# A change to a kernel

A Trainium2 kernel in Tile for eight cores. Each change is traced through the code before it is run; then its result is given, and at the end why.

## The inputs

From the reference program:

~~~python
D_MODEL = 1024
BATCH = 1
SEQ = 1024
DEPTH = 2
N_A_LAYERS = DEPTH // 2
N_B_LAYERS = DEPTH - N_A_LAYERS
MLSTM_HEADS = 8
MLSTM_QK_DIM = D_MODEL // 2 // MLSTM_HEADS
MLSTM_V_DIM = D_MODEL // MLSTM_HEADS
MLSTM_CHUNK = 64
MLSTM_SPLITS = [MLSTM_HEADS * MLSTM_QK_DIM, MLSTM_HEADS * MLSTM_QK_DIM, MLSTM_HEADS * MLSTM_V_DIM,
                MLSTM_HEADS * MLSTM_V_DIM, MLSTM_HEADS, MLSTM_HEADS]
MLSTM_IN = sum(MLSTM_SPLITS)
FOX_HEADS = 16
FOX_HEAD_DIM = D_MODEL // FOX_HEADS
FOX_BLOCK = 128
D_FF = 2816
CONV_WIDTH = 3
EPS = 1e-6
kernel_name = 'hybrid_mlstm_fox_yoco_trunk'
_drawn_inputs = setup_float32
def setup_float32(seed: int = 0) -> dict:
    key = jax.random.key(0)
    ks = jax.random.split(key, 24)
    D, H = D_MODEL, MLSTM_HEADS
    f32 = jnp.float32
    def nrm(k, shape, scale):
        return jax.random.normal(k, shape, f32) * scale
    def gain(k, shape):
        return 1.0 + 0.05 * jax.random.normal(k, shape, f32)
    x = jax.random.normal(ks[0], (BATCH, SEQ, D), f32)
    norm_mix_pre = gain(ks[1], (DEPTH, D))
    norm_mix_post = gain(ks[2], (DEPTH, D))
    norm_ffn_pre = gain(ks[3], (DEPTH, D))
    norm_ffn_post = gain(ks[4], (DEPTH, D))
    mlstm_w_in = nrm(ks[5], (N_A_LAYERS, D, MLSTM_IN), D ** -0.5)
    mlstm_b_gate = jnp.concatenate([
        nrm(ks[6], (N_A_LAYERS, H), 0.1),
        jax.random.uniform(ks[7], (N_A_LAYERS, H), f32, minval=3.0, maxval=6.0)], axis=-1)
    mlstm_norm = gain(ks[8], (N_A_LAYERS, H * MLSTM_V_DIM))
    mlstm_w_out = nrm(ks[9], (N_A_LAYERS, H * MLSTM_V_DIM, D), (H * MLSTM_V_DIM) ** -0.5)
    kv_norm = gain(ks[10], (D,))
    kv_w = nrm(ks[11], (D, 2 * D + FOX_HEADS), D ** -0.5)
    kv_b_f = jax.random.uniform(ks[12], (FOX_HEADS,), f32, minval=1.0, maxval=6.0)
    fox_w_qg = nrm(ks[13], (N_B_LAYERS, D, 2 * D), D ** -0.5)
    fox_w_out = nrm(ks[14], (N_B_LAYERS, D, D), D ** -0.5)
    ffn_w_up = nrm(ks[15], (DEPTH, D, 2 * D_FF), D ** -0.5)
    ffn_conv_w = nrm(ks[16], (DEPTH, CONV_WIDTH, 2 * D_FF), CONV_WIDTH ** -0.5)
    ffn_conv_b = nrm(ks[17], (DEPTH, 2 * D_FF), 0.02)
    ffn_w_down = nrm(ks[18], (DEPTH, D_FF, D), D_FF ** -0.5)
    return {'x': x, 'norm_mix_pre': norm_mix_pre, 'norm_mix_post': norm_mix_post,
            'norm_ffn_pre': norm_ffn_pre, 'norm_ffn_post': norm_ffn_post,
            'mlstm_w_in': mlstm_w_in, 'mlstm_b_gate': mlstm_b_gate, 'mlstm_norm': mlstm_norm,
            'mlstm_w_out': mlstm_w_out, 'kv_norm': kv_norm, 'kv_w': kv_w, 'kv_b_f': kv_b_f,
            'fox_w_qg': fox_w_qg, 'fox_w_out': fox_w_out, 'ffn_w_up': ffn_w_up,
            'ffn_conv_w': ffn_conv_w, 'ffn_conv_b': ffn_conv_b, 'ffn_w_down': ffn_w_down}
def setup_float32(seed=0):
    import zlib
    import numpy as np
    out = dict(_drawn_inputs(seed))
    spreads = {}
    factors = {}
    for name, (base, spread) in spreads.items():
        noise = np.random.default_rng([zlib.crc32(name.encode()), seed]).standard_normal(out[name].shape)
        drawn = base * np.exp(spread * noise) if base else spread * noise
        out[name] = __import__('jax').numpy.asarray(drawn.astype(out[name].dtype))
    for name, factor in factors.items():
        out[name] = (out[name] * factor).astype(out[name].dtype)
    return out
def setup_inputs():
    return {k: jnp.asarray(v).astype(jnp.bfloat16) for k, v in setup_float32(0).items()}
~~~

## The kernel

This version passes the check below. Parts that the changes do not touch are left out, as marked.

~~~python
from contextlib import ExitStack
from concourse import bass, mybir
from concourse.replica_groups import get_cc_xor_peer_info
F32 = mybir.dt.float32
BF = mybir.dt.bfloat16
ACT = mybir.ActivationFunctionType
ALU = mybir.AluOpType
AX = mybir.AxisListType
G8 = [list(range(8))]
EPS = 1e-6
D = 1024
NEG = -1.0e30
SEGS = ((0, 304), (304, 304), (608, 272), (880, 144))
NCH = 11
# ... lines 15 to 17 left out
def kernel(tc, ins, outs):
    nc = tc.nc
    pid = nc.partition_id()
    V, A, P, T, Y = nc.vector, nc.scalar, nc.gpsimd, nc.tensor, nc.sync
    sync_dep = mybir.DependencyInfo(mybir.DependencyClass.Sync, mybir.DependencyReason.DATA)
    with ExitStack() as es:
        cst = es.enter_context(tc.sbuf_pool(name="cst", bufs=1))
        wts = es.enter_context(tc.sbuf_pool(name="wts", bufs=1))
# ... lines 26 to 29 left out
        sml = es.enter_context(tc.sbuf_pool(name="sml", bufs=2))
        es.enter_context(tc.manual_schedule())
        mmp = es.enter_context(tc.psum_pool(name="mmp", bufs=1))
        tpp = es.enter_context(tc.psum_pool(name="tpp", bufs=2))
        turn_of = {"mm": 0, "lo": 0, "hi": 0}
        def mm_tile(name, k=None):
# ... lines 36 to 38 left out
            return mmp.tile([128, 1024], F32, name=f"{name}_{k}", offset=4096 * (k % 3))
        def bank(name, which):
            k = turn_of[which]
            turn_of[which] += 1
            return mmp.tile([128, 512], F32, name=f"{name}_{which}{k}", offset=2048 * (k % 3 + (3 if which == "hi" else 0)))
        def tp_tile(shape, dt, name):
            return tpp.tile(shape, dt, name=name, tag="tp")
        def rtile(shape, dt, name, off):
            return reg.tile(shape, dt, name=name, tag=name, offset=off)
        def r2tile(shape, dt, name, off):
            return rg2.tile(shape, dt, name=name, tag=name, offset=off)
        def after(inst, *deps):
            for d in deps:
                if d is not None:
                    tc.add_manual_dep(inst.ins, d.ins.name, sync_dep, reason="dma_gate")
            return inst
        A.preload_act_table_set("natural_log_exp_and_others")
        x_sb = cst.tile([128, D], BF, name="x_sb")
        Y.dma_start(out=x_sb[:], in_=ins["x"][0])
        nrow = cst.tile([40, 128], BF, name="nrow")
        A.dma_start(out=nrow[0:16, :], in_=ins["norm_mix_pre"].rearrange("l (k p) -> (l k) p", p=128))
# ... lines 60 to 62 left out
        A.dma_start(out=wg[:], in_=w_in[:, :, 3072:3088])
        bgb = cst.tile([128, 16], BF, name="bgb")
        A.dma_start(out=bgb[:], in_=ins["mlstm_b_gate"][0:1, :].partition_broadcast(128))
        Y.dma_start(out=win[:, :, 0:64], in_=w_in[:, :, bass.ds(pid * 64, 64)])
        Y.dma_start(out=win[:, :, 64:128], in_=w_in[:, :, bass.ds(pid * 64 + 512, 64)])
        Y.dma_start(out=win[:, :, 128:256], in_=w_in[:, :, bass.ds(pid * 128 + 1024, 128)])
        Y.dma_start(out=nrow[16:32, :], in_=ins["norm_ffn_pre"].rearrange("l (k p) -> (l k) p", p=128))
        Y.dma_start(out=nrow[32:40, :], in_=ins["kv_norm"].rearrange("(k p) -> k p", p=128))
        mnw = cst.tile([128, 128], BF, name="mnw")
        Y.dma_start(out=mnw[:], in_=ins["mlstm_norm"][0:1, :].partition_broadcast(128))
# ... lines 73 to 76 left out
        idb = cst.tile([128, 128], BF, name="idb")
# ... lines 78 to 91 left out
        def junk():
            return tmp.tile([128, 512], BF, name="jk", tag="jk", bufs=1)
        def warm(n):
            w = mmp.tile([128, 512], F32, name="warm", offset=10240)
            for _ in range(n):
                T.matmul(w[:], idb[:], x_sb[:, 0:512], start=True, stop=True)
        def stats(proj, wb, name, xres=None):
            st = sml.tile([128, 3, 5], F32, name="st")
            V.memset(st[:, :, 4:5], 0.0)
            V.memset(st[:, 0, 4:5], EPS)
            yw = act.tile([128, D], BF, name=name + "yw", tag="yw")
            ys = {}
            def y_sq(q):
                n = SEGS[q][1]
                A.activation(junk()[:, 0:n], ys[q], ACT.Square, scale=1.0 / 32, accum_out=st[:, 0, q : q + 1])
            def y_w(q):
                sl = slice(SEGS[q][0], sum(SEGS[q]))
                V.tensor_tensor(yw[:, sl], ys[q], wb[:, sl], ALU.mult)
            def yw_sq(q):
                c, n = SEGS[q]
                if xres is not None:
                    A.activation(junk()[:, 0:n], yw[:, c : c + n], ACT.Square, scale=1.0 / 32, accum_out=st[:, 1, q : q + 1])
            def yw_x(q):
                c, n = SEGS[q]
                if xres is not None:
                    jv = tmp.tile([128, 320], BF, name="jv", tag="jv", bufs=1)
                    V.tensor_tensor_reduce(jv[:, 0:n], yw[:, c : c + n], xres[:, c : c + n], 2.0 / D, 0.0, ALU.mult, ALU.add, st[:, 2, q : q + 1])
            for q in range(4):
                ys[q] = proj(q)
                if q < 3:
                    y_sq(q)
                    y_w(q)
                    if q:
                        yw_sq(q - 1)
                    if q < 2:
                        yw_x(q)
            y_w(3)
            yw_sq(2)
            y_sq(3)
            yw_x(2)
            yw_sq(3)
            yw_x(3)
            sm = sml.tile([128, 3], F32, name="sm")
            k = 3 if xres is not None else 1
            V.tensor_reduce(sm[:, 0:k], st[:, 0:k, :], AX.X, ALU.add)
            return yw, sm
        def turned(xb, dB, yw=None, dA=None):
            hps = [tp_tile([128, 4, 128], F32, "hps") for _ in range(2)]
            for kt in range(8):
                sl = slice(kt * 128, kt * 128 + 128)
                o = hps[kt // 4][:, kt % 4, :]
                T.matmul(o, xb[:, sl], dB[:], start=True, stop=yw is None)
# ... lines 144 to 156 stand in the diff
            V.tensor_scalar(t1[:], s1[:], 0.0, EPS, ALU.max, ALU.add)
            r2 = rstd(t1[:], "r2")
            dB = diag(r2[:], "dB")
            dA = diag(r[:], "dA", r2[:])
            return r, yw, s1, turned(xb, dB, yw, dA)
        def update(r, yw, xres, name):
            x1 = xres if name != "a" else act.tile([128, D], F32, name=name + "x", tag="xr")
            x1b = act.tile([128, D], BF, name=name + "xb", tag="xb")
            V.scalar_tensor_tensor(x1[:], yw[:], r[:], xres[:], ALU.mult, ALU.add)
            A.copy(x1b[:], x1[:])
            return x1, x1b
        mixA = cst.tile([128, 8, 128], BF, name="mixA")
        hal = act.tile([128, 9, 16], BF, name="hal")
        V.memset(hal[:, 0:1, :], 0.0)
        def enter_layer(*more):
            blk = ExitStack()
            halls = [rtile([128, 8, 256], BF, f"hall{p}", p * 4096) for p in range(4)]
            cc = blk.enter_context(
                tc.collective(replica_groups=G8, shared_outs=[*(h[:] for h in halls), mixA[:], hal[:, 1:9, :], *more], sems=6 + len(more))
            )
            return blk, cc, halls
        own = []
        def gather(hps, wcol, cc, halls):
            srcs = [r2tile([128, 256], BF, f"hs{p}", 512 * p) for p in range(4)]
            own.append(srcs)
            if wcol is None:
                for p in range(2):
                    A.copy(srcs[p][:], hps[0][:, 2 * p : 2 * p + 2, :])
                    V.tensor_copy(srcs[2 + p][:], hps[1][:, 2 * p : 2 * p + 2, :])
            else:
                for p in range(2):
                    for q in range(2):
                        kt = 2 * p + q
                        A.activation(
                            srcs[p][:, q * 128 : q * 128 + 128], hps[0][:, kt, :], ACT.Copy, scale=ncol[:, wcol + kt : wcol + kt + 1]
                        )
                    V.tensor_tensor(
                        srcs[2 + p][:].rearrange("p (k t) -> p k t", k=2),
                        hps[1][:, 2 * p : 2 * p + 2, :],
                        ncol[:, wcol + 4 + 2 * p : wcol + 6 + 2 * p].unsqueeze(2).broadcast_to([128, 2, 128]),
                        ALU.mult,
                    )
            def send(*ps):
                incs = [cc.remote_dma_broadcast_einops(halls[p][:], srcs[p][:], remote_sem=cc.sems[p], repeat="R p f -> S p R f") for p in ps]
                for p, n in zip(ps, incs):
                    cc.wait_inc(cc.sems[p], n, acquire=[halls[p][:]])
            return halls, send
        def hrhs(halls, kt, hf):
            o = (kt % 2) * 128
            return halls[kt // 2][:, 4 * hf : 4 * hf + 4, o : o + 128]
        def hlhs(halls, kt, r):
            o = (kt % 2) * 128
            return halls[kt // 2][:, r, o : o + 128]
        def a2a(src, cc):
            n = cc.remote_dma_broadcast_einops(mixA[:], src, remote_sem=cc.sems[4], rearrange="R p S f -> S p R f")
            cc.wait_inc(cc.sems[4], n, acquire=[mixA[:]])
        def out_proj(mixA, wo, then=None):
# ... lines 214 to 222 left out
        def log_sigmoid(z, n, name, out=None):
            az = sml.tile([128, n], F32, name=name + "az")
            V.scalar_tensor_tensor(az[:], z, -1.0, z, ALU.mult, ALU.min)
            e = sml.tile([128, n], F32, name=name + "e")
            A.activation(e[:], az[:], ACT.Exp)
            A.activation(e[:], e[:], ACT.Ln, bias=ones[:, 0:1])
            lf = sml.tile([128, n], F32, name=name + "lf")
            V.scalar_tensor_tensor(lf[:] if out is None else out, z, 0.0, e[:], ALU.min, ALU.subtract)
            return lf
        def cumsum(lf, nh, name):
            n = nh * 8
            cs = tp_tile([128, 2 * n], F32, name + "cs")
            T.matmul(cs[:, 0:n], utri[:], lf, start=True, stop=True)
            T.matmul(cs[:, n : 2 * n], ones[:], lf, start=True, stop=True)
            inc = sml.tile([128, nh, 9], F32, name=name + "inc")
            V.memset(inc[:, :, 0:1], 0.0)
            for h in range(nh):
                V.tensor_tensor_scan(inc[:, h, 1:9], ones[:, 0:8], cs[:, n + 8 * h : n + 8 * h + 8], 0.0, ALU.mult, ALU.add)
            F = sml.tile([128, nh, 8], F32, name=name + "F")
            V.tensor_tensor(F[:], cs[:, 0:n].rearrange("p (h b) -> p h b", b=8), inc[:, :, 0:8], ALU.add)
            return F
        def split3(src, dst, name):
            nx = sml.tile(list(src.shape), F32, name=f"{name}r")
            V.tensor_copy(dst(0), src)
            V.tensor_tensor(dst(1), src, dst(0), ALU.subtract)
            V.tensor_tensor(nx[:], src, dst(0), ALU.subtract)
            V.tensor_tensor(dst(2), nx[:], dst(1), ALU.subtract)
        def piece(i, hf):
            t0 = max(128 * i, 512 * hf)
            return t0, 512 * hf + 512 - t0
        gr = rtile([128, 8, 16], F32, "gr", 43008)
        blk, cc, halls = enter_layer(gr[:])
# ... lines 255 to 262 left out
        s0 = cst.tile([128, 1], F32, name="s0")
# ... lines 264 to 266 left out
        ncol = cst.tile([128, 40], F32, name="ncol")
# ... lines 268 to 270 left out
        hps = turned(x_sb, dB)
        H, send = gather(hps, 0, cc, halls)
        send(0, 1, 2)
        warm(2)
        gps = tp_tile([128, 16], F32, "gps")
        for kt in range(8):
            T.matmul(gps[:], own[0][kt // 2][:, kt % 2 * 128 : kt % 2 * 128 + 128], wg[:, kt, :], start=kt == 0, stop=kt == 7)
        warm(3)
        gs = sml.tile([128, 16], F32, name="gs")
        V.tensor_tensor(gs[:], gps[:], bgb[:], ALU.add)
        log_sigmoid(gs[:, 8:16], 8, "lm", gs[:, 8:16])
        n = cc.remote_dma_broadcast_einops(gr[:], gs[:], remote_sem=cc.sems[6], repeat="R p f -> S p R f")
        cc.wait_inc(cc.sems[6], n, acquire=[gr[:]])
# ... lines 284 to 291 left out
        mkrb = cst.tile([128, 128], BF, name="mkrb")
# ... lines 293 to 311 left out
        first_mm = None
        ac = act.tile([128, 8], F32, name="ac")
        abc = []
        for kt in range(8):
            for hf in range(2):
                m = T.matmul(qk[hf][:], win[:, kt, 0:128], hrhs(H, kt, hf), start=kt == 0, stop=kt == 7)
                first_mm = first_mm or m
# ... lines 319 to 329 left out
            elif kt == 3:
                gz = act.tile([128, 2, 8], F32, name="gz")
                for g in (1, 0):
                    V.tensor_copy(gz[:, g, :], gr[:, :, bass.ds(pid + 8 * g, 1)].rearrange("p r o -> p (r o)"))
                cs = tp_tile([128, 16], F32, "lmcs")
                T.matmul(cs[:, 8:16], ones[:], gz[:, 1, :], start=True, stop=True)
                T.matmul(cs[:, 0:8], utri[:], gz[:, 1, :], start=True, stop=True)
                inc = sml.tile([128, 9], F32, name="lminc")
                V.memset(inc[:, 0:1], 0.0)
                V.tensor_tensor_scan(inc[:, 1:9], ones[:, 0:8], cs[:, 8:16], 0.0, ALU.mult, ALU.add)
                V.tensor_sub(ac[:], gz[:, 0, :], cs[:, 0:8])
                Fs = sml.tile([128, 8], F32, name="Fs")
                V.tensor_copy(Fs[:], cs[:, 0:8])
                V.tensor_sub(ac[:], ac[:], inc[:, 0:8])
                a3 = sml.tile([128, 24], BF, name="a3")
                split3(ac[:], lambda k: a3[:, 8 * k : 8 * k + 8], "sa")
            elif kt == 5:
                atp = tp_tile([24, 128], BF, "atp")
                T.transpose(atp[:], a3[:], idb[:])
                aT = sml.tile([24, 128], BF, name="aT")
                V.tensor_copy(aT[:], atp[:])
        after(Y.dma_start(out=win[:, :, 256:384], in_=w_in[:, :, bass.ds(pid * 128 + 2048, 128)]), first_mm)
        wo = [wts.tile([128, 8, D], BF, name="wo0", tag="wo")]
        def load_wo(t, src, *dep):
            sv = src.rearrange("(r p) d -> p r d", p=128)
            for q in range(4):
                after(Y.dma_start(out=t[:, 2 * q : 2 * q + 2, :], in_=sv[:, 2 * q : 2 * q + 2, :]), *dep)
        def load_up(l, c, *dep):
            w = wts.tile([128, 8, 512], BF, name=f"wup{l}_{c}", tag=f"wup{c}")
            src = ins["ffn_w_up"][l].rearrange("(k p) c -> p k c", p=128)
            for gv in range(2):
                c0 = gv * 2816 + c * 256
                after(Y.dma_start(out=w[:, :, gv * 256 : gv * 256 + 256], in_=src[:, :, c0 : c0 + 256]), dep[gv * (len(dep) - 1)] if dep else None)
            return w
        def load_down(l, c, *dep):
            w = rtile([128, 2, D], BF, f"wdn{l}_{c}", c * 4096)
            src = ins["ffn_w_down"][l].rearrange("(f p) d -> p f d", p=128)
            after(Y.dma_start(out=w[:], in_=src[:, 2 * c : 2 * c + 2, :]), *dep)
            return w
        wpost = []
        def load_wpost(nm, l, *dep):
            t = cst.tile([128, D], BF, name=f"{nm}{l}", tag="wpost", bufs=2)
            after(Y.dma_start(out=t[:], in_=ins[nm][l : l + 1, :].partition_broadcast(128)), *dep)
            wpost.append(t)
        load_wpost("norm_mix_post", 0)
        load_wo(wo[0], ins["mlstm_w_out"][0])
        wup = [[load_up(0, 0)]]
        cwr = act.tile([44, 2, 4, 128], BF, name="cwr", tag="xb")
# ... lines 378 to 385 stand in the diff
        ops = []
        def o_proj(rs):
            for r in rs:
                if r % 4 == 0:
                    ops.append(mmp.tile([128, 512], F32, name=f"ops{r // 4}", offset=2048 * (r // 4)))
                for kt in range(8):
                    T.matmul(ops[r // 4][:, r % 4 * 128 : r % 4 * 128 + 128], hlhs(H, kt, r), win[:, kt, 256:384], start=kt == 0, stop=kt == 7)
        qT = rtile([64, D], BF, "qT", 24576)
        kT = rtile([64, D], BF, "kT", 26624)
        Mb = rtile([128, D], F32, "Mb", 16384)
        def run_max(hf):
            sl = slice(hf * 512, hf * 512 + 512)
            V.tensor_tensor_scan(
                Mb[:, sl], ones[:, 0:1].broadcast_to([128, 512]), abc[hf][:], 0.0 if hf == 0 else Mb[:, 511:512], ALU.mult, ALU.max
            )
        def v_out(g, copy):
            copy(vaug[:, 2 * g : 2 * g + 2, 0:128], kv[g][:, 0:384].rearrange("p (r c) -> p r c", c=192)[:, :, 64:192])
        th = act.tile([128, D], BF, name="th", tag="xr")
        hsT = r2tile([128, 8, 128], BF, "hsT", 0)
        enm = act.tile([128, 8], F32, name="enm")
        pt = [rtile([128, 384], BF, f"pt{c}", 32768 + 1024 * c) for c in range(4)]
        qs = rtile([64, D], BF, "qs", 20480)
        kp = rtile([128, 12, 64], BF, "kp", 22528)
        e2 = rtile([64, 768], F32, "e2", 28672)
        Sb = rtile([64, 387], BF, "Sb", 31744)
        e1 = sml.tile([128, 12], F32, name="e1")
        SO = (0, 0, 2, 6)
        def k_out(hf):
            A.copy(kT[:, 512 * hf : 512 * hf + 512], qk[hf][64:128, :])
        def q_out(hf):
            A.activation(qT[:, 512 * hf : 512 * hf + 512], qk[hf][0:64, :], ACT.Copy, scale=0.125)
        def exps(c):
            for k in range(2):
                i = 2 * c + k
                o, w = 256 * k, 256 - 128 * k
                A.activation(pt[c][:, o : o + w], Mb[:, 128 * i : 128 * i + w], ACT.Exp, bias=ac[:, i : i + 1], scale=-1.0)
                dd = pt[c][:, o : o + 128]
                P.affine_select(dd, dd, pattern=[[1, 128]], compare_op=ALU.is_ge, fill=0.0, base=0, channel_multiplier=-1)
        def scores(c):
            ps = tp_tile([128, 384], F32, "stp")
            for k in range(2):
                i = 2 * c + k
                o, w = 256 * k, 256 - 128 * k
                T.matmul(ps[:, o : o + w], kT[:, 128 * i : 128 * i + 128], qT[:, 128 * i : 128 * i + w], start=True, stop=True)
            return lambda: V.tensor_tensor(pt[c][:], ps[:], pt[c][:], ALU.mult)
# ... lines 431 to 556 left out
        f0 = head_norm(0, n0)
# ... lines 558 to 589 left out
        def ffn(hps, l, wcol, name, mid, upd, cc, blk, enter):
# ... lines 591 to 598 left out
            n = cc.remote_dma_broadcast_einops(
                hal[:, 1:9, :], hb[:].rearrange("p k t -> p (k t)"), remote_sem=cc.sems[5], repeat="R p f -> S p R f"
            )
            cc.wait_inc(cc.sems[5], n, acquire=[hal[:, 1:9, :]])
# ... lines 603 to 610 left out
            halo = V.tensor_copy(hT[:, :, 0:2], hal[:, bass.ds(pid, 1), :].rearrange("p o (k t) -> p (o k) t", t=2))
# ... lines 612 to 619 left out
            for c in range(NCH):
                u = mm_tile("up", c + 1)
                w = wup[l][c]
                for gv in range(2):
                    for q in range(2):
                        o = gv * 512 + q * 256
                        for kt in range(8):
                            T.matmul(
# ... lines 628 to 630 left out
                for gv in range(2):
                    y = ys[gv]
                    us = tmp.tile([128, 2, 130], F32, name=f"us{gv}", tag=f"us{gv}")
                    A.copy(us[:], u[:, gv * 512 : gv * 512 + 512].rearrange("p (q c) -> p q c", c=256)[:, :, 0:130])
                    for q in range(2):
                        ft = gv * 22 + 2 * c + q
                        w0, w1, w2, wb = (cw[l][:, j, ft : ft + 1] for j in range(4))
                        if gv == 0:
                            A.activation(y[:, q, :], us[:, q, 2:130], ACT.Identity, bias=wb, scale=w2)
                        else:
                            (V if c == NCH - 1 else P).tensor_scalar(y[:, q, :], us[:, q, 2:130], w2, wb, ALU.mult, ALU.add)
                    for q in range(2):
                        ft = gv * 22 + 2 * c + q
                        w0, w1, w2, wb = (cw[l][:, j, ft : ft + 1] for j in range(4))
                        V.scalar_tensor_tensor(y[:, q, :], us[:, q, 1:129], w1, y[:, q, :], ALU.mult, ALU.add)
                    for q in range(2):
                        ft = gv * 22 + 2 * c + q
                        w0, w1, w2, wb = (cw[l][:, j, ft : ft + 1] for j in range(4))
                        V.scalar_tensor_tensor(y[:, q, :], us[:, q, 0:128], w0, y[:, q, :], ALU.mult, ALU.add)
                if prev:
                    gate(*prev)
                prev = (c, ys)
            gate(*prev)
            A.preload_act_table_set("natural_log_exp_and_others")
            y2 = [mmp.tile([128, 512], F32, name=f"ydn{q}", offset=2048 * q) for q in range(4)]
            def dn(f, q):
                c, n = SEGS[q]
                T.matmul(y2[q][:, 0:n], gall[:, f, :], wdn[l][f // 2][:, f % 2, c : c + n], start=f == 0, stop=f == 21)
            nf = (16, 14)[l]
            for f in range(nf):
                for q in range(4):
                    dn(f, q)
            entered = enter()
            def seg(q):
                for f in range(nf, 22):
                    dn(f, q)
                return y2[q][:, 0 : SEGS[q][1]]
            return seg, res, entered
        wdn = []
# ... lines 670 to 684 stand in the diff
            wup[1] += [load_up(1, 10, halo)]
            wdn.append([load_down(1, c, halo) for c in range(NCH)])
        def enter_last():
            blk = ExitStack()
            fins = [rtile([128, 8, 256], BF, f"fin{p}", 4096 * p) for p in range(4)]
# ... lines 690 to 742 stand in the diff
            P.memset(kTh[h][64:96, :], 0.0)
            P.memset(kTh[h][64:65, :], 1.0)
# ... lines 745 to 794 stand in the diff
            def block(jj, c0):
# ... lines 796 to 805 stand in the diff
                V.tensor_scalar(nmb[:], mx[:, :, 0], -1.0, None, ALU.mult)
            def rows():
                mr = tp_tile([128, 512], F32, "mr")
                for jj in range(4):
                    T.matmul(mr[64:65, jj * 128 : jj * 128 + 128], nmb[:, jj : jj + 1], idb[:], start=True, stop=True)
                A.copy(qTh[h][hf][64:65, :], mr[64:65, :])
            blocks = [lambda jj=jj, c0=c0: block(jj, c0) for jj in range(4) for c0 in ((0, 512) if hf else (0,))]
            return blocks, neg, rows
# ... lines 814 to 835 stand in the diff
            op = tp_tile([128, 4, 66], F32, "op")
            for jj in range(4):
                jb = 4 * hf + jj
                for i in range(jb + 1):
                    pt, o, t0 = where2[h, hf, i]
                    c = o + 128 * jb - t0
                    T.matmul(op[:, jj, 0:65], pt[:, c : c + 128], va2[:, i, h, 0:65], start=i == 0, stop=i == jb)
            rs = sml.tile([128, 4], F32, name="rs")
            V.reciprocal(rs[:], op[:, :, 64])
            for jj in range(4):
                V.scalar_tensor_tensor(
                    og[hf][:, jj, h * 64 : h * 64 + 64], op[:, jj, 0:64], rs[:, jj : jj + 1], sg[:, 4 * hf + jj, h * 64 : h * 64 + 64], ALU.mult, ALU.mult
                )
        def turn(hf):
            tpt = tp_tile([128, 512], BF, "ogt")
# ... lines 851 to 874 stand in the diff
        ev1 = turn(0)
        wup[1] += [load_up(1, c, ev1) for c in range(7, 10)]
        A.preload_act_table_set("gelu_apprx_tanh_and_others")
        a2a(ogT[:], cc)
        warm(6)
        r, yw, s3, hps = post(out_proj(mixA, wo[1]), x2, x2b, s2[:], wpost[2], "c")
        y3, (x3, _), (blk, cc, fins) = ffn(hps, 1, 24, "f1", mid1, lambda: update(r, yw, x2, "c"), cc, blk, enter_last)
        yw, sm = stats(y3, wpost[3], "l")
        r = rstd(sm[:, 0:1], "r1")
        outv = outs[0][0].rearrange("(r p) f -> p r f", p=128)
        for p in range(4):
            sl = slice(p * 256, p * 256 + 256)
            V.scalar_tensor_tensor(fins[p][:, 0, :], yw[:, sl], r[:], x3[:, sl], ALU.mult, ALU.add)
        for arm in tc.SwitchCoreId([mybir.EngineType.Pool]):
            me = arm.logical % 8
            routes = [get_cc_xor_peer_info(arm.logical - me + k, k, node_id_4=arm.node_id_4) for k in range(8)]
            if not me:
                cc.wait_entry_barrier(synchronizes=[f[:, 1:8, :] for f in fins])
            for p in range(4):
                if me:
                    cc.remote_dma(
                        fins[p][:, me, :],
                        fins[p][:, 0, :],
                        remote_sem=cc.sems[p],
                        pid=routes[me].peer_pid,
                        routing_id=routes[me].peer_routing_id,
                        dma_engine_mask=routes[me].peer_dma_mask,
                    )
                else:
                    cc.wait_inc(cc.sems[p], sum(x.peer_dma_mask.bit_count() for x in routes[1:]), acquire=[fins[p][:, 1:8, :]])
        blk.close()
        with tc.If(pid == 0):
            for p in range(4):
                Y.dma_start(out=outv[:, :, p * 256 : p * 256 + 256], in_=fins[p][:])
~~~

## The check

Each version is built for the chip and then run in the instruction-level simulator with its race detector on. The run must end, and the outputs must be finite and agree with the reference within bounds. A version can fail by a data race, a semaphore race, a deadlock, NaN or inf, wrong values, a read of memory that it has not written, or a refusal by the build. The simulator fills memory that was never written with NaN and refuses most reads of bytes that still belong to an earlier tile. Tile gives a tile its slot at its first write; tiles of one tag take their slots in the order in which the code first writes them, while other ready work may be reordered; a deadlock over slots is found when the kernel is built. The race detector takes semaphore waits and drains, with what follows from them, as order. Queue order serves between TensorE's matmuls and transposes, except in the row-tile case below; on another engine it does not order a compute instruction's write after an earlier compute instruction's read, whatever the distance. It also counts as data races, when nothing orders them, two engines on one PSUM bank and 32-partition quadrant, reads included; two matmuls from different row tiles of one tiling mode into one bank and quadrant; and two Pool instructions in which different Q7 cores both read or both write the same 16 partitions, the cores being counted from each operand's start partition. A wait on an engine's compute instruction covers its earlier compute instructions. Most reads of SBUF or PSUM bytes last written under another tensor's name are refused, padding included.

## Change 1, to the kernel above

~~~diff
--- before.py
+++ after.py
@@ -144,13 +144,15 @@
                 if yw is not None:
                     T.matmul(o, yw[:, sl], dA[:], start=False, stop=True)
             return hps
-        def post(proj, xres, xb, s0, wb, name):
+        def post(proj, xres, xb, s0, wb, name, hook=None):
             yw, sm = stats(proj, wb, name, xres)
             warm(14)
             r = rstd(sm[:, 0:1], "r1")
             u = sml.tile([128, 1], F32, name="u")
             V.reciprocal(u[:], sm[:, 0:1])
             V.scalar_tensor_tensor(u[:], u[:], sm[:, 1:2], s0, ALU.mult, ALU.add)
+            if hook:
+                hook()
             s1 = sml.tile([128, 1], F32, name="s1")
             V.scalar_tensor_tensor(s1[:], sm[:, 2:3], r[:], u[:], ALU.mult, ALU.add)
             t1 = sml.tile([128, 1], F32, name="t1")
@@ -378,8 +380,8 @@
         for l in range(2):
             Y.dma_start(out=cwr[:, l, 0:3, :], in_=ins["ffn_conv_w"][l].rearrange("j (t p) -> t j p", p=128))
             Y.dma_start(out=cwr[:, l, 3, :], in_=ins["ffn_conv_b"][l].rearrange("(t p) -> t p", p=128))
-        bfx = cst.tile([128, 2], BF, name="bfx")
-        Y.dma_start(out=bfx[:], in_=ins["kv_b_f"].rearrange("(o c) -> o c", o=1)[:, bass.ds(pid * 2, 2)].partition_broadcast(128))
+        bfx = cst.tile([128, 16], BF, name="bfx")
+        Y.dma_start(out=bfx[:], in_=ins["kv_b_f"].rearrange("(o c) -> o c", o=1).partition_broadcast(128))
         load_wpost("norm_ffn_post", 0)
         wup[0] += [load_up(0, 1), load_up(0, 2)]
         sgw = r2tile([128, 8, 128], BF, "sgw", 4160)
@@ -670,15 +672,16 @@
         wkq_ = []
         def mid0(halo):
             wup[0] += [load_up(0, c, halo) for c in range(6, NCH)]
-            wdn.append([load_down(0, c, halo) for c in range(NCH)])
-            wkq = wts.tile([128, 8, 514], BF, name="wkq", tag="wqk")
+            wdn.append([load_down(0, c, halo) for c in range(9)])
+            wkq = wts.tile([128, 8, 528], BF, name="wkq", tag="wqk")
             kvw = ins["kv_w"].rearrange("(k p) c -> p k c", p=128)
             qgw = ins["fox_w_qg"][0].rearrange("(k p) c -> p k c", p=128)
+            after(Y.dma_start(out=wkq[:, :, 512:528], in_=kvw[:, :, 2048:2064]), halo)
+            wdn[0] += [load_down(0, c, halo) for c in range(9, NCH)]
             after(Y.dma_start(out=wkq[:, :, 0:128], in_=kvw[:, :, bass.ds(pid * 128, 128)]), halo)
-            after(Y.dma_start(out=wkq[:, :, 128:256], in_=kvw[:, :, bass.ds(pid * 128 + 1024, 128)]), halo)
-            after(Y.dma_start(out=wkq[:, :, 256:258], in_=kvw[:, :, bass.ds(pid * 2 + 2048, 2)]), halo)
-            after(Y.dma_start(out=wkq[:, :, 258:386], in_=qgw[:, :, bass.ds(pid * 128 + 1024, 128)]), halo)
-            after(Y.dma_start(out=wkq[:, :, 386:514], in_=qgw[:, :, bass.ds(pid * 128, 128)]), halo)
+            after(Y.dma_start(out=wkq[:, :, 128:256], in_=qgw[:, :, bass.ds(pid * 128, 128)]), halo)
+            after(Y.dma_start(out=wkq[:, :, 256:384], in_=kvw[:, :, bass.ds(pid * 128 + 1024, 128)]), halo)
+            after(Y.dma_start(out=wkq[:, :, 384:512], in_=qgw[:, :, bass.ds(pid * 128 + 1024, 128)]), halo)
             wkq_.append(wkq)
         def mid1(halo):
             load_wpost("norm_ffn_post", 1, halo)
@@ -690,53 +693,12 @@
             cc = blk.enter_context(tc.collective(replica_groups=G8, shared_outs=[f[:, 1:8, :] for f in fins], sems=4))
             return blk, cc, fins
         r, yw, s1, hps = post(out_proj(mixA, wo[0]), x_sb, x_sb, s0[:], wpost[0], "a")
-        y1, (x1, x1b), (blk, cc, halls) = ffn(hps, 0, 16, "f0", mid0, lambda: update(r, yw, x_sb, "a"), cc, blk, enter_layer)
-        r, yw, s2, hps = post(y1, x1, x1b, s1[:], wpost[1], "b")
-        H, send = gather(hps, None, cc, halls)
-        send(0, 1, 2, 3)
+        gr2 = []
+        def enter_fox():
+            gr2.append(rtile([128, 8, 16], F32, "gr2", 31744))
+            return enter_layer(gr2[0][:])
+        y1, (x1, x1b), (blk, cc, halls) = ffn(hps, 0, 16, "f0", mid0, lambda: update(r, yw, x_sb, "a"), cc, blk, enter_fox)
         (wkq,) = wkq_
-        for c0, c1, w0 in ((0, 258, 32), (258, 514, 8)):
-            for kt in range(8):
-                V.tensor_scalar(wkq[:, kt, c0:c1], wkq[:, kt, c0:c1], ncol[:, w0 + kt : w0 + kt + 1], None, ALU.mult)
-        warm(9)
-        x2, x2b = update(r, yw, x1, "b")
-        vps = [mmp.tile([128, 1024], F32, name=f"fvps{g}", offset=4096 * g) for g in range(2)]
-        kps = [mmp.tile([128, 512], F32, name=f"fkps{g}", offset=8192 + 2048 * g) for g in range(2)]
-        first_mm = None
-        for kt in range(8):
-            for r_ in range(8):
-                c0 = (r_ % 4) * 256
-                m = T.matmul(
-                    vps[r_ // 4][:, c0 : c0 + 130],
-                    hlhs(H, kt, r_),
-                    wkq[:, kt, 128:258],
-                    start=kt == 0 and c0 % 512 == 0,
-                    stop=kt == 7 and c0 % 512 > 0,
-                )
-                first_mm = first_mm or m
-            for hf in range(2):
-                T.matmul(kps[hf][:], wkq[:, kt, 0:128], hrhs(H, kt, hf), start=kt == 0, stop=kt == 7)
-        wup.append([load_up(1, c, first_mm) for c in range(4)])
-        wo.append(wts.tile([128, 8, D], BF, name="wo1", tag="wo"))
-        load_wpost("norm_mix_post", 1)
-        load_wo(wo[1], ins["fox_w_out"][0], first_mm)
-        wup[1] += [load_up(1, c, first_mm) for c in range(4, 7)]
-        va2 = r2tile([128, 8, 2, 66], BF, "va2", 2048)
-        V.memset(va2[:, :, :, 64:65], 2.0)
-        bfxf = cst.tile([128, 2], F32, name="bfxf")
-        V.tensor_copy(bfxf[:], bfx[:])
-        c6 = act.tile([128, 8, 2, 32], BF, name="c6")
-        V.memset(c6[:], 0.0)
-        c6v = c6[:].rearrange("p b h c -> p h b c")
-        fz = act.tile([128, 2, 8], F32, name="fz")
-        for rg in range(2):
-            pv_ = vps[rg][:].rearrange("p (r c) -> p r c", c=256)
-            V.tensor_tensor(
-                fz[:, :, 4 * rg : 4 * rg + 4].rearrange("p h b -> p b h"),
-                pv_[:, :, 128:130],
-                bfxf[:].unsqueeze(1).broadcast_to([128, 4, 2]),
-                ALU.add,
-            )
         kTh = [rtile([99, D], BF, f"kTh{h}", 16384 + 2048 * h) for h in range(2)]
         qTh = [[rtile([99, 512], BF, f"qTh{h}{hf}", 20480 + 1024 * (2 * h + hf)) for hf in range(2)] for h in range(2)]
         for h in range(2):
@@ -745,50 +707,91 @@
             for hf in range(2):
                 P.memset(qTh[h][hf][64:96, :], 0.0)
                 P.memset(qTh[h][hf][96:99, :], 1.0)
-        q1 = tp_tile([128, 512], F32, "q1")
-        def q_proj(ps, hf, kts):
-            for kt in kts:
-                T.matmul(ps[:], wkq[:, kt, 386:514], hrhs(H, kt, hf), start=kt == 0, stop=kt == 7)
-        q_proj(q1, 1, range(5))
-        lf2 = log_sigmoid(fz[:].rearrange("p h b -> p (h b)"), 16, "lx")
+        c6 = act.tile([128, 8, 2, 32], BF, name="c6")
+        P.memset(c6[:], 0.0)
+        c6v = c6[:].rearrange("p b h c -> p h b c")
+        def fold(eng, c0, c1, w0):
+            for kt in range(8):
+                eng.tensor_scalar(wkq[:, kt, c0:c1], wkq[:, kt, c0:c1], ncol[:, w0 + kt : w0 + kt + 1], None, ALU.mult)
+        def fold_f():
+            V.tensor_tensor(wkq[:, :, 512:528], wkq[:, :, 512:528], ncol[:, 32:40].unsqueeze(2).broadcast_to([128, 8, 16]), ALU.mult)
+        r, yw, s2, hps = post(y1, x1, x1b, s1[:], wpost[1], "b", fold_f)
+        H, send = gather(hps, None, cc, halls)
+        send(0, 1)
+        gps = tp_tile([128, 16], F32, "gps")
+        for kt in range(8):
+            T.matmul(gps[:], own[1][kt // 2][:, kt % 2 * 128 : kt % 2 * 128 + 128], wkq[:, kt, 512:528], start=kt == 0, stop=kt == 7)
+        warm(8)
+        gs = sml.tile([128, 16], F32, name="gs")
+        V.tensor_tensor(gs[:], gps[:], bfx[:], ALU.add)
+        log_sigmoid(gs[:], 16, "lx", gs[:])
+        A.preload_act_table_set("exp_and_others")
+        n = cc.remote_dma_broadcast_einops(gr2[0][:], gs[:], remote_sem=cc.sems[6], repeat="R p f -> S p R f")
+        cc.wait_inc(cc.sems[6], n, acquire=[gr2[0][:]])
+        send(2, 3)
+        fold(V, 0, 128, 32)
+        fold(V, 128, 256, 8)
+        fold(P, 256, 384, 32)
+        fold(P, 384, 512, 8)
+        va2 = r2tile([128, 8, 2, 66], BF, "va2", 2048)
+        V.memset(va2[:, :, :, 64:65], 2.0)
+        mkw = rtile([128, 512], BF, "mkw", 40960)
+        V.memset(mkw[:, 0:384], 0.0)
+        V.tensor_copy(mkw[:, 384:512], mkrb[:])
+        kps = [mmp.tile([128, 512], F32, name=f"fkps{g}", offset=2048 * g) for g in range(2)]
+        q1 = mmp.tile([128, 512], F32, name="fq1", offset=4096)
+        q0 = bank("fq0", "hi")
+        first_mm = None
+        for kt in range(8):
+            for hf in range(2):
+                m = T.matmul(kps[hf][:], wkq[:, kt, 0:128], hrhs(H, kt, hf), start=kt == 0, stop=kt == 7)
+                first_mm = first_mm or m
+            for hf, ps in ((1, q1), (0, q0)):
+                T.matmul(ps[:], wkq[:, kt, 128:256], hrhs(H, kt, hf), start=kt == 0, stop=kt == 7)
+            if kt == 2:
+                lf2 = act.tile([128, 2, 8], F32, name="fz")
+                for h in range(2):
+                    V.tensor_copy(lf2[:, h, :], gr2[0][:, :, bass.ds(pid * 2 + h, 1)].rearrange("p r o -> p (r o)"))
+                Cc = cumsum(lf2[:].rearrange("p h b -> p (h b)"), 2, "lx")
+                nC = sml.tile([128, 2, 8], F32, name="nC")
+                V.tensor_scalar(nC[:], Cc[:], -1.0, None, ALU.mult)
+                split3(nC[:], lambda k: c6v[:, :, :, k], "sc")
+                x2, x2b = update(r, yw, x1, "b")
+            elif kt == 5:
+                ctp = tp_tile([35, 1024], BF, "ctp")
+                for b in range(8):
+                    T.transpose(ctp[:, b * 128 : b * 128 + 128], c6[:, b, :, :].rearrange("p h c -> p (h c)")[:, 0:35], idb[:])
+                V.tensor_copy(kTh[0][96:99, 0:512], ctp[0:3, 0:512])
+                V.tensor_copy(kTh[0][96:99, 512:1024], ctp[0:3, 512:1024])
+                A.copy(kTh[1][96:99, :], ctp[32:35, :])
+        wup.append([load_up(1, c, first_mm) for c in range(4)])
+        wo.append(wts.tile([128, 8, D], BF, name="wo1", tag="wo"))
+        load_wpost("norm_mix_post", 1)
+        load_wo(wo[1], ins["fox_w_out"][0], first_mm)
+        wup[1] += [load_up(1, c, first_mm) for c in range(4, 7)]
         A.copy(kTh[0][0:64, 0:512], kps[0][0:64, :])
-        A.copy(kTh[0][0:64, 512:1024], kps[1][0:64, :])
-        Cc = cumsum(lf2[:], 2, "lx")
-        q_proj(q1, 1, range(5, 8))
-        A.copy(kTh[1][0:64, 0:512], kps[0][64:128, :])
+        V.tensor_copy(kTh[0][0:64, 512:1024], kps[1][0:64, :])
+        A.activation(qTh[0][1][0:64, :], q1[0:64, :], ACT.Copy, scale=0.125)
+        V.tensor_copy(kTh[1][0:64, 0:512], kps[0][64:128, :])
         A.copy(kTh[1][0:64, 512:1024], kps[1][64:128, :])
-        A.activation(qTh[0][1][0:64, :], q1[0:64, :], ACT.Copy, scale=0.125)
         A.activation(qTh[1][1][0:64, :], q1[64:128, :], ACT.Copy, scale=0.125)
-        q0 = mmp.tile([128, 512], F32, name="q0", offset=8192)
-        q_proj(q0, 0, range(4))
-        nC = sml.tile([128, 2, 8], F32, name="nC")
-        V.tensor_scalar(nC[:], Cc[:], -1.0, None, ALU.mult)
-        split3(nC[:], lambda k: c6v[:, :, :, k], "sc")
-        ctp = tp_tile([35, 1024], BF, "ctp")
-        for b in range(8):
-            T.transpose(ctp[:, b * 128 : b * 128 + 128], c6[:, b, :, :].rearrange("p h c -> p (h c)")[:, 0:35], idb[:])
-        q_proj(q0, 0, range(4, 8))
-        for rg in range(2):
-            pv_ = vps[rg][:].rearrange("p (r c) -> p r c", c=256)
-            for h in range(2):
-                A.copy(va2[:, 4 * rg : 4 * rg + 4, h, 0:64], pv_[:, :, h * 64 : h * 64 + 64])
-        V.tensor_copy(kTh[0][96:99, 0:512], ctp[0:3, 0:512])
-        V.tensor_copy(kTh[0][96:99, 512:1024], ctp[0:3, 512:1024])
-        A.copy(kTh[1][96:99, :], ctp[32:35, :])
-        A.preload_act_table_set("exp_and_others")
         A.activation(qTh[0][0][0:64, :], q0[0:64, :], ACT.Copy, scale=0.125)
         A.activation(qTh[1][0][0:64, :], q0[64:128, :], ACT.Copy, scale=0.125)
         sg = r2tile([128, 8, 128], BF, "sgx", 4160)
-        gps = [tp_tile([128, 512], F32, "gps0"), mmp.tile([128, 512], F32, name="gps1", offset=10240)]
-        def g_proj(r_):
+        vg = {}
+        def vg_proj(r_):
+            if r_ % 2 == 0:
+                vg[0] = bank("vg", "hi")
+            ps = vg[0]
             for kt in range(8):
-                T.matmul(
-                    gps[r_ // 4][:, r_ % 4 * 128 : r_ % 4 * 128 + 128], hlhs(H, kt, r_), wkq[:, kt, 258:386], start=kt == 0, stop=kt == 7
-                )
-        def g_out(g):
-            th = junk()
-            A.activation(th[:, 0:512], gps[g][:], ACT.Tanh, scale=0.5)
-            P.tensor_scalar(sg[:, 4 * g : 4 * g + 4, :].rearrange("p r c -> p (r c)"), th[:, 0:512], 1.0, None, ALU.add)
+                T.matmul(ps[:, r_ % 2 * 256 : r_ % 2 * 256 + 256], hlhs(H, kt, r_), wkq[:, kt, 256:512], start=kt == 0, stop=kt == 7)
+            if r_ % 2:
+                pw = ps[:].rearrange("p (r c) -> p r c", c=256)
+                A.copy(va2[:, r_ - 1 : r_ + 1, :, 0:64], pw[:, :, 0:128].rearrange("p r (h c) -> p r h c", c=64))
+                th = junk()
+                tv = th[:, 0:256].rearrange("p (r c) -> p r c", c=128)
+                A.activation(tv, pw[:, :, 128:256], ACT.Tanh, scale=0.5)
+                P.tensor_scalar(sg[:, r_ - 1 : r_ + 1, :], tv, 1.0, None, ALU.add)
         def pass1(h, hf):
             mx = sml.tile([128, 4, 2], F32, name="mx")
             nmb = sml.tile([128, 4], BF, name="nmb")
@@ -796,10 +799,13 @@
                 w = min(512, 128 * (4 * hf + jj) + 128 - c0)
                 last = c0 == 512 * hf
                 ps = bank("s1", "lo")
-                T.matmul(ps[:, 0:w], qTh[h][hf][:, 128 * jj : 128 * jj + 128], kTh[h][:, c0 : c0 + w], start=True, stop=not last)
+                T.matmul(ps[:, 0:w], qTh[h][hf][:, 128 * jj : 128 * jj + 128], kTh[h][:, c0 : c0 + w], start=True, stop=True)
+                m = mx[:, jj, c0 // 512 : c0 // 512 + 1]
                 if last:
-                    T.matmul(ps[:, w - 128 : w], idb[:], mkrb[:], start=False, stop=True)
-                V.tensor_reduce(mx[:, jj, c0 // 512 : c0 // 512 + 1], ps[:, 0:w], AX.X, ALU.max)
+                    jm = rtile([128, 512], BF, "jm", 41984)
+                    V.tensor_tensor_reduce(jm[:, 0:w], ps[:, 0:w], mkw[:, 512 - w : 512], 1.0, -3.0e38, ALU.add, ALU.max, m)
+                else:
+                    V.tensor_reduce(m, ps[:, 0:w], AX.X, ALU.max)
             def neg():
                 if hf:
                     V.tensor_tensor(mx[:, :, 0], mx[:, :, 0], mx[:, :, 1], ALU.max)
@@ -814,22 +820,41 @@
         og = [tmp.tile([128, 4, 128], BF, name=f"og{hf}", tag="ho") for hf in range(2)]
         ogT = r2tile([128, 8, 128], BF, "ogT", 0)
         where2 = {}
+        def pt_tile(h, hf, gi):
+            if hf == 0:
+                off = ((31744, 39936, 43008), (44032, None, 24576))[h][gi]
+                if off is None:
+                    return r2tile([128, 384], BF, "pg", 6208)
+            else:
+                off = 24576 + 1024 * (8 * h + gi)
+            return rtile([128, 512], BF, f"pf{h}{hf}{gi}", off)
         def pass2(h, hf):
             def group(gi, ids):
                 ps = bank("s2", "hi")
-                pt = rtile([128, 512], BF, f"pf{h}{gi}", 24576 + 1024 * (8 * h + gi))
+                pt = pt_tile(h, hf, gi)
                 o = 0
+                dgs = []
                 for i in ids:
                     t0, w = piece(i, hf)
                     dg = 128 * i >= 512 * hf
                     T.matmul(
-                        ps[:, o : o + w], kTh[h][:, 128 * i : 128 * i + 128], qTh[h][hf][:, t0 - 512 * hf : t0 - 512 * hf + w], start=True, stop=not dg
+                        ps[:, o : o + w],
+                        kTh[h][:, 128 * i : 128 * i + 128],
+                        qTh[h][hf][:, t0 - 512 * hf : t0 - 512 * hf + w],
+                        start=True,
+                        stop=hf == 1 or not dg,
                     )
-                    if dg:
+                    if dg and hf == 0:
                         T.matmul(ps[:, o : o + 128], idb[:], mktb[:], start=False, stop=True)
+                    elif dg:
+                        dgs.append(o)
                     where2[h, hf, i] = (pt, o, t0)
                     o += w
                 A.activation(pt[:, 0:o], ps[:, 0:o], ACT.Exp)
+                for d in dgs:
+                    P.affine_select(
+                        pt[:, d : d + 128], pt[:, d : d + 128], pattern=[[1, 128]], compare_op=ALU.is_ge, fill=0.0, base=0, channel_multiplier=-1
+                    )
             ids = ((0,), (1,), (2, 3)) if hf == 0 else ((0,), (1,), (2,), (3,), (4,), (5,), (6, 7))
             return [lambda gi=gi, x=x: group(gi, x) for gi, x in enumerate(ids)]
         def pv(h, hf):
@@ -851,24 +876,20 @@
             for jj in range(4):
                 T.transpose(tpt[:, jj * 128 : jj * 128 + 128], og[hf][:, jj, :], idb[:])
             return A.copy(ogT[:, 4 * hf : 4 * hf + 4, :], tpt[:].rearrange("p (j c) -> p j c", c=128))
-        def weave(*lists):
-            steps = sorted((k / len(x), n, k) for n, x in enumerate(lists) for k in range(len(x)))
-            for _, n, k in steps:
-                lists[n][k]()
         (a01, n01, r01), (a11, n11, r11), (a00, n00, r00), (a10, n10, r10) = (pass1(h, hf) for hf in (1, 0) for h in (0, 1))
         b01, b11, b00, b10 = (pass2(h, hf) for hf in (1, 0) for h in (0, 1))
-        g = [lambda k=k: g_proj(k) for k in range(8)]
+        G = [lambda k=k: vg_proj(k) for k in range(8)]
         def run(*steps):
             for x in steps:
                 x()
-        run(*a01[0:2], g[0], *a01[2:4], g[1], *a01[4:6], g[2], *a01[6:8], n01)
-        run(g[3], lambda: g_out(0), *a11[0:2], g[4], a11[2], r01, g[5], a11[3], b01[0], a11[4], g[6], a11[5], b01[1], g[7], lambda: g_out(1))
-        run(*a11[6:8], n11, b01[2], *a00[0:2], b01[3], b01[4], a00[2], r11, a00[3], n00, b01[5], *a10[0:2], b01[6], a10[2], r00)
-        run(b11[0], a10[3], n10, b11[1], b11[2])
+        run(G[0], *a01[0:2], G[1], *a01[2:5], G[2], *a01[5:8], n01)
+        run(G[3], *a11[0:2], G[4], r01, a11[2], b01[0], a11[3], b01[1], a11[4], G[5], b01[2], a11[5], b01[3], a11[6], b01[4], a11[7], n11)
+        run(b01[5], *a00[0:2], b01[6], G[6], r11, a00[2], b11[0], a00[3], n00, b11[1], *a10[0:2], G[7], b11[2], r00, *a10[2:4], n10)
+        run(b11[3], b00[0], b11[4], b11[5], r10, b11[6], b00[1], b00[2])
         pv(0, 1)
-        run(b11[3], r10, b11[4], b11[5], b11[6], b00[0])
+        run(b10[0], b10[1])
         pv(1, 1)
-        run(b00[1], b10[0], b00[2], b10[1], b10[2])
+        run(b10[2])
         pv(0, 0)
         turn(1)
         pv(1, 0)
~~~

### Trace

1. The hunks in order.
 - `post` gains `hook`, called between two VectorE ops.
 - `bfx` becomes [128,16]. `wkq` becomes [128,8,528] in tag `wqk`, in the order k, q, v, g, f. The f load moves ahead of `wdn` 9 and 10.
 - `enter_fox` adds `gr2` (reg 31744) and so `sems[6]`. The forget gates are computed per token block and broadcast.
 - The `kTh`/`qTh` memsets move ahead of `post`. `c6` is now cleared by `P.memset`. Folds are split over V and P, and `mkw`/`jm` appear at 40960 and 41984.
 - Projections become `kps`, `q1`, `q0` and the paired `vg` banks. `pass1` masks on VectorE. `pass2` with hf=1 masks with `affine_select`. `pt_tile` gives new offsets, and the run lists are rewritten.

2. Are the `wkq` columns read as loaded? k is 0:128, folded with `ncol` 32. q is 128:256 from `pid * 128`, folded with 8. v is 256:384 (32) and g is 384:512 (8). f is 512:528 from 2048:2064, folded by `fold_f` with `ncol[:, 32:40]`. Readers use 0:128, 128:256, 256:512 and 512:528. In `vg_proj` the first 128 of each 256 go to `va2` and the rest to tanh. The columns agree.

3. Forget gates. `own[1]` is the second gather, unscaled because `wcol` is None. The product has tokens on partitions and 16 heads along the free dimension. `bfx` [128,16] is added, and `log_sigmoid` writes back in place over `gs`, elementwise on one engine. The broadcast fills `gr2[:, r, :]`, and `lf2[:, h, :]` takes column `pid * 2 + h` for r = 0..7, so `cumsum(..., 2, ...)` gets h*8+b as before. The read follows `cc.wait_inc(cc.sems[6], n, acquire=[gr2[0][:]])`.

4. Semaphores. `sems=6 + len(more)` gives seven. Indices 0-3 serve halls, 4 `mixA`, 5 the halo and 6 `gr2`, one stream each. Every core sends 0,1, then `gr2`, then 2,3 in the same order, so no core waits for something its peer sends only after a matching wait. No shared count appears.

5. Does `gr2` land on a live weight? It covers 31744..32256, inside `wdn0_7` (28672..32768), which holds f=14,15. `nf = (16, 14)[l]` makes layer 0 emit f=0..15 before `entered = enter()`, so its readers precede. `kTh`/`qTh` at 16384..24576 sit on `wdn0_4` and `wdn0_5`, f=8..11, also emitted. `mkw` at 40960 lies on `wdn0_10`, whose last reads are in `seg`, emitted inside `post` before `mkw`.

6. Score tiles. hf=1 uses 24576..31744 for h=0 and 32768..39936 for h=1. hf=0 uses 31744, 39936 and 43008, then 44032, rg2 6208 and 24576. Only 24576 reuses a live name, `pf010`. Its reader `pv(0, 1)` is emitted before `run(b10[2])`, so that reuse follows its last read. `jm` ends at 43008. The rg2 tile ends at 6976, after `sgx` ends at 6208. Other tiles of the pool are left out, so that limit cannot be decided.

7. PSUM. `kps` and `q1` take bytes 0..6144 and the later "lo" banks reuse them after the copies. "hi" has three banks. Between G[4] and G[5] come b01[0] and b01[1], making three live banks at most. Between G[6] and G[7] come b11[0] and b11[1], again three. In a `vg` bank the even block finishes before the odd block's `start` clears bits. The Trainium skill's PSUM page says bits, not data, are cleared, so the even block survives. ScalarE and VectorE read `kps[0]` on partitions 0:64 and 64:128, which are different quadrants.

8. Masks. For jj=0, hf=1, the last block has w=128 and reads `mkw[:, 384:512]`, which is `mkrb`. For jj=3, w=512, giving zeros and then `mkrb`. One PSUM input and one SBUF input are legal on VectorE. In `pass2` hf=1 exponentials of future positions are computed unmasked: with a bias near 1 the mean decay is roughly 0.4 per token, so some 50 over 127 tokens, below the float32 exp limit near 88. `affine_select` then zeroes s > t, and `pv` reads afterwards.

9. Run order. `n01` precedes `r01`, which precedes b01[0]. `r11` precedes b11[0], `r00` precedes b00[0], and `r10` precedes b10[0]. G[7] precedes every `pv`. The cumsum at kt=2 follows the `gr2` wait. No cycle is visible.

10. New neighbours on Pool. The moved block ends with `P.memset(qTh[h][hf][64:96, :], 0.0)` and `P.memset(qTh[h][hf][96:99, :], 1.0)`, followed at once by `P.memset(c6[:], 0.0)`. Counted from the start partition, core 0 writes 64..79 and core 1 80..95 in the first form, and core 0 writes 96..98 in the second. In the `c6` memset cores 4, 5 and 6 write 64..79, 80..95 and 96..111. So different cores write the same 16-partition groups in consecutive Pool instructions.

11. Does anything order them? `c6` is a fresh tile under its own name, whose former clearing was `V.memset(c6[:], 0.0)`. Its bytes are not those of `qTh`, so no data dependency asks for a wait, and no printed manual dependency adds one. The Trainium skill's GPSIMD page says consecutive Pool instructions are not a barrier: a core starts the next one when its own share is done. The check's rule names partitions and counts read with read too, which reads as a conflict on the partition group rather than on bytes. Under that reading this pair is a race.

12. Was the old placement ordered? Formerly the memsets stood after `send(0, 1, 2, 3)`. Pool's sends needed the gathered sources, which need `seg` down to f=21 and so every gated `ys`. Earlier full-height Pool ops, such as `tensor_scalar` for c=9, had therefore ended. The next full-height Pool op, on `sg`, waited for tanh behind matmuls that read the memset rows. Now the memsets' own bytes make them wait for the `wdn0_4`/`wdn0_5` readers, f up to 11. `gate(5)` follows c=6 work, so the c=9 op (core 4 on 64..79) is not covered by that chain either. The move removed the waits on one side, and `c6` lost separation on the other.

13. Space otherwise: `wkq` grows 224 bytes per partition and `bfx` 28. The total cannot be formed because other tiles are left out.

14. Weighing. Layout, values, semaphores and slot reuse hold on the printed lines. The rg2 growth is undecidable. The one fault with lines behind it is the unordered Pool pair around `P.memset(c6[:], 0.0)`, present on every schedule, with the early `kTh` memset against c=9 as a second. It rests on taking the partition rule as independent of bytes. The likeliest failure is a data race on Pool; if the rule needs shared bytes, a pass is expected.

Verdict before the run: it fails with a data race (chance of passing: 42 in 100).

### Result

The version passed the check.

## Why change 1 passed

A near version deadlocked:

~~~text
concourse.bass_interp.DeadlockException: Deadlock detected!
Tile s2_hi14_2107 (needed by I-2109, InstMatmult from kernel.py::840) is waiting for a slot of tag 'offset=10240 bytes=2048 bufs=1 align_bytes=32' of pool 'mmp' (bufs=1); all of that tag's slots are held by vg_hi11_2067.
If the tiles on a line above must be live at the same time, raise bufs= for their tag or give some of them another tag.
If tiles on the same bytes must be live at the same time, give one of them other bytes, for example with offset= or a larger ring window.
[cut]
~~~

From that version to this one:

~~~diff
--- before.py
+++ after.py
@@ -885,5 +885,5 @@
         run(G[0], *a01[0:2], G[1], *a01[2:5], G[2], *a01[5:8], n01)
         run(G[3], *a11[0:2], G[4], r01, a11[2], b01[0], a11[3], b01[1], a11[4], G[5], b01[2], a11[5], b01[3], a11[6], b01[4], a11[7], n11)
-        run(b01[5], *a00[0:2], b01[6], G[6], r11, a00[2], b11[0], a00[3], n00, b11[1], *a10[0:2], b11[2], G[7], r00, *a10[2:4], n10)
+        run(b01[5], *a00[0:2], b01[6], G[6], r11, a00[2], b11[0], a00[3], n00, b11[1], *a10[0:2], G[7], b11[2], r00, *a10[2:4], n10)
         run(b11[3], b00[0], b11[4], b11[5], r10, b11[6], b00[1], b00[2])
         pv(0, 1)
~~~

The tightest place is the "hi" ring of three banks. `bank` gives tile k the offset `2048 * (k % 3 + 3)`, and each `vg` tile stays open from an even `G` to the next odd one. At most two "hi" tiles may be opened between those two.

Counting `fq0` as 0 fits the message. `G[0]`, `G[2]`, `G[4]` open 1, 2, 3; `b01[0]` to `b01[6]` open 4 to 10; `G[6]` opens 11; `b11[0]`, `b11[1]`, `b11[2]` open 12, 13, 14. Tiles 11 and 14 both lie at 10240, as `s2_hi14` and `vg_hi11` do in the message.

In the near version `b11[2], G[7]` put the matmul into tile 14 ahead of the matmuls that finish tile 11. Tile 11 could not be released until `G[7]` and its reads, and TensorE's written order held `G[7]` behind `b11[2]`. Tile found that cycle while building.

Here `G[7], b11[2]` completes tile 11 first. The earlier pair holds too: `G[4]` is tile 3, `b01[0]` and `b01[1]` are 4 and 5, and `G[5]` comes before `b01[2]`, tile 6, which reuses 3's bank. The deciding rule is the code's modulo-three offset plus the slot rule in the message.

On a chip. No chip run of this version is shown, and a pass in the simulator leaves that open.

The trace in hindsight. Steps 11, 12 and 14 went wrong; step 10's count of cores and partitions stands. Step 11 took the pair as unordered because "no printed manual dependency adds one", and step 14 ranked it a race "present on every schedule". `P.memset(c6[:], 0.0)` and the `qTh` memsets write distinct tiles, as step 11 itself noted, but the check's rule is about the same 16 partitions, so distinct bytes alone do not clear the pair. What the step lacked is a ground for calling the pair unordered: the semaphore waits are placed when the kernel is built, and the printed lines do not show them. The detector reported no race; why is not shown, since no run isolates this pair. Step 12's second suspect, the early memsets against the c=9 `tensor_scalar`, rests on the same inference; both pairs are in the passing version. Step 12's account of the old order also has a gap: `g_out(0)` follows only the `a01` matmuls, which read the memset rows of h=0, while the h=1 rows, cleared later on Pool, are first read by `a11`, written after it.

Step 7 counted the three banks correctly and closed the real risk, without saying that one more "hi" tile before `G[7]` would deadlock.

Step 6's "Only 24576 reuses a live name" overlooks the 31744 tile over `gr2`; it is harmless, since `gr2` is last read at `kt == 2`.

To carry over. When a reordered list of steps shares a fixed ring of PSUM banks and TensorE keeps the written order, as under `tc.manual_schedule()`, number the tiles in written order and check that each tile's last matmul and its reads come before the first matmul of the tile that reuses its bank. Before calling two Pool writes on the same 16 partitions a race, remember that the printed lines do not show the waits that the build places.
